# A change to a kernel

A Trainium2 kernel in Tile. Each change is traced through the code before it is run; then its result is given, and at the end why.

## The inputs

From the reference program:

~~~python
D_MODEL = 2048
BATCH = 1
SEQ = 256
DEPTH = 1
ATTN_WIDTH = D_MODEL // 2
HEAD_DIM_ATTN = 128
N_HEADS_ATTN = ATTN_WIDTH // HEAD_DIM_ATTN
DILATION_PATTERNS = ((128, 1), (512, 4), (2048, 16))
RET_WIDTH = D_MODEL // 2
N_HEADS_RET = 4
RET_V_DIM = RET_WIDTH // N_HEADS_RET
RET_QK_DIM = RET_V_DIM // 2
RET_CHUNK = 128
MIX_WIDTH = ATTN_WIDTH + RET_WIDTH
IN_SPLIT_SIZES = (ATTN_WIDTH, ATTN_WIDTH, ATTN_WIDTH, ATTN_WIDTH,
                  N_HEADS_RET * RET_QK_DIM, N_HEADS_RET * RET_QK_DIM, RET_WIDTH, RET_WIDTH)
IN_PROJ_WIDTH = sum(IN_SPLIT_SIZES)
IN_SPLIT_IDX = tuple(int(i) for i in np.cumsum(IN_SPLIT_SIZES)[:-1])
NORM_EPS = 1e-6
MASK_VALUE = -1e30
DEPTH_2 = 2
N_A = DEPTH_2 // 2
N_B = DEPTH_2 - N_A
A_QK_DIM = 128
A_V_DIM = 2 * A_QK_DIM
A_HEADS = D_MODEL // A_V_DIM
A_WIDTH = A_HEADS * A_V_DIM
B_HEAD_DIM = 128
B_HEADS = D_MODEL // B_HEAD_DIM
B_WIDTH = B_HEADS * B_HEAD_DIM
BLOCK = 128
NEG = -1e30
EPS = 1e-5
_drawn_inputs = setup_inputs
def setup_inputs(seed=0):
    out = dict(first_inputs(seed))
    for name, value in second_inputs(seed + 1).items():
        if name != "x":
            out[name + "_2"] = value
    return out
def setup_inputs(seed=0):
    import zlib
    import numpy as np
    out = dict(_drawn_inputs(seed))
    spreads = {}
    factors = {'norm_gain': 8.0,
     'b_ada': 3.62,
     'final_gain': 2.694,
     'b_mod_2': 5.839,
     'a_lam_k2_2': 8.0,
     'a_subln_g_2': 8.0,
     'kv_b_mod_2': 8.0}
    for name, (base, spread) in spreads.items():
        noise = np.random.default_rng([zlib.crc32(name.encode()), seed]).standard_normal(out[name].shape)
        drawn = base * np.exp(spread * noise) if base else spread * noise
        out[name] = __import__('jax').numpy.asarray(drawn.astype(out[name].dtype))
    for name, factor in factors.items():
        out[name] = (out[name] * factor).astype(out[name].dtype)
    return out
~~~

## The kernel

This version passes the check below. Parts that the changes do not touch are left out, as marked.

~~~python
import math
from contextlib import ExitStack
import concourse.bass as bass
import concourse.tile as tile
from concourse import mybir
from concourse.masks import make_identity
from concourse._compat import with_exitstack
F32 = mybir.dt.float32
F32R = mybir.dt.float32r
I32 = mybir.dt.int32
AF = mybir.ActivationFunctionType
ALU = mybir.AluOpType
AX = mybir.AxisListType
P = 128
S = 256
D = 2048
KT = 16
CW = 1024
NEG = -1e30
HUGE = 1e34
# ... lines 21 to 48 stand in the diff
    nc = tc.nc
    PSUM = bass.MemoryType.PSUM
    cst = ctx.enter_context(tc.tile_pool(name="cst", bufs=1))
    stp = ctx.enter_context(tc.tile_pool(name="stp", bufs=SPLIT_BUFS))
    hyp = ctx.enter_context(tc.tile_pool(name="hyp", bufs=HY_BUFS))
    blkp = ctx.enter_context(tc.tile_pool(name="blkp", bufs=15))
    tmp = ctx.enter_context(tc.tile_pool(name="tmp", bufs=2))
    drp = ctx.enter_context(tc.tile_pool(name="drp", bufs=1, space=bass.MemoryType.DRAM))
    pacc = ctx.enter_context(tc.tile_pool(name="pacc", bufs=4, space=PSUM))
    psd = ctx.enter_context(tc.tile_pool(name="psd", bufs=4, space=PSUM))
    pfree = {"ps": 4, "s": 4, "pT": 2, "bias": 2, "hy": HY_BUFS, "blk": 15}
    users = {}
    cnt = [0]
    def uid(s):
        cnt[0] += 1
        return f"{s}{cnt[0]}"
    def ptile():
        return psd.tile([P, 512], F32, tag="ps", name=uid("ps"))
    def blk():
        assert pfree["blk"] > 0
        pfree["blk"] -= 1
        return blkp.tile([P, CW], F32, tag="blk", name=uid("blk"))
    def need_blk(n_):
        return ("wait", lambda: pfree["blk"] >= n_)
    def done(name, n_, total):
        users[name] = users.get(name, 0) + 1
        if users[name] == total:
            pfree["blk"] += n_
    def t_(shape, tag, bufs=2, dt=F32):
        return tmp.tile(shape, dt, tag=tag, name=uid(tag), bufs=bufs)
    def c_(shape, name, dt=F32):
        return cst.tile(shape, dt, tag=name, name=name)
    V, AC, PE, GP = nc.vector, nc.scalar, nc.tensor, nc.gpsimd
    def mm(o, l, r, start, stop):
        PE.matmul(o, l, r, start=start, stop=stop, skip_group_check=True)
    def rsqrt(y, v, n):
        t = t_([P, n], "rsq")
        yi = y.bitcast(I32)
        V.tensor_scalar(yi, v.bitcast(I32), 1, None, op0=ALU.logical_shift_right)
        V.tensor_scalar(yi, yi, -1, 0x5F3759DF, op0=ALU.mult, op1=ALU.add)
        for _ in range(3):
            V.scalar_tensor_tensor(t, y, -0.5, y, op0=ALU.mult, op1=ALU.mult)
            V.tensor_tensor(t, t, v, op=ALU.mult)
            V.scalar_tensor_tensor(y, t, 1.5, y, op0=ALU.add, op1=ALU.mult)
    class Sched:
        def __init__(self):
            self.act, self.queue, self.width, self.freed = [], [], WIDTH, 0
        def add(self, gen, front=False):
            if front:
                self.act.insert(0, [gen, None])
            else:
                self.queue.append(gen)
# ... lines 101 to 135 left out
                return ptile() if arg == "ps" else True
# ... lines 137 to 148 left out
        def until(self, cond):
            n = 0
            while not cond():
                self.tick()
                n += 1
                assert n < 400, "stuck"
    sched = Sched()
    ready = set()
    def when(*keys):
        return ("wait", lambda: all(k in ready for k in keys))
    ident = c_([P, P], "ident")
    make_identity(nc, ident)
    ones = c_([P, P], "ones")
# ... lines 162 to 165 left out
    vc, v1, v2, v3 = c_([P, 32], "vc"), c_([P, 80], "v1"), c_([P, P], "v2"), c_([P, P], "v3")
    cth, cact = c_([P, 32], "cth"), c_([P, 32], "cact")
# ... lines 168 to 179 left out
        AC.activation(cth, vc, AF.Tanh, scale=0.5)
        V.scalar_tensor_tensor(cact, cth, 1.0, vc, op0=ALU.add, op1=ALU.mult)
        V.tensor_scalar(cact, cact, 0.5, None, op0=ALU.mult)
# ... lines 183 to 199 left out
        for i, nm in enumerate(("a_lam_q1_2", "a_lam_k1_2", "a_lam_q2_2", "a_lam_k2_2")):
# ... lines 201 to 207 left out
        return stp.tile([P, CW], F32, tag="raw", name=uid("raw"), bufs=RAW_BUFS)
    xT = c_([P, KT, S], "xT")
    ss = c_([P, 4], "ss")
    rst = c_([P, 512], "rst")
# ... lines 212 to 218 left out
        AC.activation(t, t, AF.Square, accum_out=ss[:, 2 * ti + hf : 2 * ti + hf + 1])
# ... lines 220 to 227 left out
    def broadcast_cols(cols, dst):
        nn = len(cols)
        dg = t_([P, 512], "s", 4)
        for i, c in enumerate(cols):
            V.tensor_scalar(dg[:, i * P : (i + 1) * P], ident, c, None, op0=ALU.mult)
        pb = ptile()
        mm(pb[:, 0 : nn * P], ones, dg[:, 0 : nn * P], True, True)
        AC.copy(dst[:, 0 : nn * P], pb[:, 0 : nn * P])
# ... lines 236 to 238 left out
        for _ in range(4):
# ... lines 240 to 261 left out
        for _ in range(4):
# ... lines 263 to 305 left out
        p_, n_ = shape
# ... lines 307 to 311 left out
        V.tensor_scalar(u, e, 2.0, None, op0=ALU.add)
        V.reciprocal(u, u)
        V.tensor_tensor(u, u, e, op=ALU.mult)
        V.tensor_tensor(e, u, u, op=ALU.mult)
# ... lines 316 to 319 left out
        V.tensor_tensor(w, w, u, op=ALU.mult)
        V.tensor_scalar(u, x, 0.0, None, op0=ALU.min)
# ... lines 322 to 324 left out
    subc = c_([P, 2], "subc")
# ... lines 326 to 338 left out
        V.tensor_scalar(afg, fgain, ALPHA, None, op0=ALU.mult)
# ... lines 340 to 351 left out
        V.tensor_scalar(lam, lam, LAM_INIT, None, op0=ALU.add)
    A1, B1 = c_([P, KT], "A1"), c_([P, KT], "B1")
    A2, B2 = c_([P, KT], "A2"), c_([P, KT], "B2")
    A3, B3 = c_([P, KT], "A3"), c_([P, KT], "B3")
    A4, B4 = c_([P, KT], "A4"), c_([P, KT], "B4")
    g1c, g2c = c_([P, KT], "g1c"), c_([P, KT], "g2c")
# ... lines 358 to 382 left out
        for kt in range(4 * i, 4 * i + 4):
# ... lines 384 to 403 left out
    def mod_ss(w, ccol, A, B, bshift, bscale, gain, beta, key, i):
        v = w.rearrange("(k p) (g n) -> k p g n", p=P, n=D)
        def src(kt):
            return v[kt, :, 0:2, i * 512 : (i + 1) * 512]
        return Slice(src, ccol, lambda sl: shift_scale(sl, i, A, B, bshift, bscale, gain, beta, (key, i)))
    def mod_gate(w, ccol, i, done, row=None):
# ... lines 410 to 414 left out
    ss1 = [mod_ss(w_ada, 0, A1, B1, lambda: bada[:, 0:16], lambda: bada[:, 16:32], lambda: ngain, None, "h1", i)
           for i in range(4)]
    ss2 = [mod_ss(wm0, 16, A2, B2, lambda: v2[:, 0:16], lambda: v2[:, 16:32], lambda: fgain, None, "h2", i)
           for i in range(4)]
    ss3 = [mod_ss(wkv, 16, A3, B3, lambda: v2[:, 96:112], lambda: v2[:, 112:128], lambda: v3[:, 0:16],
                  lambda: v3[:, 16:32], "h3", i) for i in range(4)]
    ss4 = [mod_ss(wm1, 16, A4, B4, lambda: v2[:, 48:64], lambda: v2[:, 64:80], lambda: v3[:, 0:16],
                  lambda: v3[:, 16:32], "h4", i) for i in range(4)]
    gt1 = [mod_gate(w_ada, 0, i, lambda sl, i=i: gate_cols(sl, i, g1c, lambda: bada[:, 32:48], "g1")) for i in range(2)]
    gt2 = [mod_gate(wm0, 16, i, lambda sl, i=i: gate_cols(sl, i, g2c, lambda: v2[:, 32:48], "g2")) for i in range(2)]
    gt3 = [mod_gate(wm1, 16, i, lambda sl, i=i: gate_rows(sl, i),
                    a["b_mod_2"][1:2, 2 * D + i * CW : 2 * D + (i + 1) * CW]) for i in range(2)]
    H = {}
    def hy_tile():
# ... lines 429 to 460 stand in the diff
        def more():
            rest()
            AC.activation(x, x, AF.Identity, bias=ab0[:, kt : kt + 1], scale=ag0[:, kt : kt + 1])
            ready.add(("xa", kt))
        return more
    makers = {"h1": make_h1, "h2": make_h2, "h3": make_h3, "h4": make_h4}
    def need_h(key, kt):
        if (key, kt) not in H:
            if key[0] == "h":
                sched.until(lambda: (key, kt) in ready)
                makers[key](kt)()
            else:
                sched.until(lambda: (key, kt) in H)
# ... lines 474 to 502 stand in the diff
            o = r.banks[0][:, 0:S]
            mm(o, hi[:, w], h[:, 0, :], ck.first and j == 0, False)
            mm(o, hi[:, w], h[:, 1, :], False, False)
            mm(o, lo[:, w], h[:, 0, :], False, ck.last and j == 7)
# ... lines 507 to 559 stand in the diff
            AC.activation(s[:, cs], s[:, cs], AF.Exp, bias=mx[:, i : i + 1], accum_out=sm[:, i : i + 1])
    def biased(s, pscore, bias, groups, mx):
        for cs, i in groups:
            V.tensor_tensor_reduce(s[:, cs], pscore[:, cs], bias[:, cs], 1.0, -3.0e38, ALU.add, ALU.max,
                                   mx[:, i : i + 1])
    FULL = [(slice(0, 256), 0), (slice(256, 512), 1)]
    CAUS = [(slice(0, 256), 0), (slice(256, 384), 1)]
    def gate_feat(kt_key, o, z):
        y = t_([P, S], "w1", W1)
        V.scalar_tensor_tensor(y, o, 0.5, z, op0=ALU.mult, op1=ALU.mult)
        hy = hy_tile()
        AC.copy(hy[:, 0, :], y)
        V.tensor_tensor(hy[:, 1, :], y, hy[:, 0, :].bitcast(F32), op=ALU.subtract)
        H[kt_key] = hy
    def dilated_head(h):
        yield when("dl", "ka", "qa")
        cs = slice((h % 4) * S, (h % 4 + 1) * S)
        q, k = T["qa"][h // 4][:, cs], T["ka"][h // 4][:, cs]
        sc = yield ("get", "ps")
        for ti in range(2):
# ... lines 580 to 622 left out
    def dilated_gate(h):
        yield when("za", ("dil", h))
        yield ("wait", lambda: pfree["hy"] > 0)
        cs = slice((h % 4) * S, (h % 4 + 1) * S)
# ... lines 627 to 632 left out
        for ti, o in ((0, o0), (1, o1)):
# ... lines 634 to 638 left out
        V.tensor_scalar(dst, dst, 0.5, None, op0=ALU.mult)
# ... lines 640 to 643 left out
        cs = slice(h * S, (h + 1) * S)
        q, k = T["qkr"][0][:, cs], T["qkr"][1][:, cs]
        sc = yield ("get", "ps")
# ... lines 647 to 656 left out
        V.tensor_tensor(w, w, s, op=ALU.add)
        yield
        V.scalar_tensor_tensor(s, sc, QS, w, op0=ALU.mult, op1=ALU.mult)
# ... lines 660 to 664 left out
        for ti in range(2):
# ... lines 666 to 674 left out
    def tok_gate(o, rs, z, keys, col):
        yield ("get", "s")
        y = t_([P, 512], "s", 4)
        for ti in range(2):
# ... lines 679 to 689 left out
        yield ("wait", lambda: pfree["hy"] > 1)
        for b in range(2):
            hy = hy_tile()
            src = tr[:, b * S : (b + 1) * S]
# ... lines 694 to 701 left out
        yield ("free", "ps")
    def ret_gate(h):
        yield when("zr", ("ret", h))
        cs = slice(h * S, (h + 1) * S)
        yield from tok_gate([T["qkr"][0][:, cs], T["qkr"][1][:, cs]], rs_ret[:, 2 * h : 2 * h + 2],
                            [T["zr"][0][:, cs], T["zr"][1][:, cs]], [("y1", 8 + 2 * h), ("y1", 9 + 2 * h)], None)
# ... lines 708 to 835 stand in the diff
    def causal_transpose(tr, s):
        for i, c in enumerate((256, 0, 128)):
            PE.transpose(tr[:, i * P : (i + 1) * P], s[:, c : c + P], ident)
    def diff_head(h):
        r_ = h // 4
        yield when(f"dq{r_}", f"dk{r_}", "cz", "cols")
        hh = h % 4
# ... lines 843 to 858 left out
        for m in range(2):
            for cs, i in CAUS:
                AC.activation(s[m][:, cs], s[m][:, cs], AF.Exp, bias=mx[:, 2 * m + i : 2 * m + i + 1],
                              scale=slope, accum_out=sm[:, 2 * m + i : 2 * m + i + 1])
        V.reciprocal(sm, sm)
        V.tensor_scalar(sm[:, 2:4], sm[:, 2:4], lam, None, op0=ALU.mult)
        for cs, i in CAUS:
# ... lines 866 to 883 left out
        cs = slice(hh * S, (hh + 1) * S)
        mm(ov[:, 0:S], pT[:, 0:P], v[0][:, cs], True, True)
        mm(ov[:, S : 2 * S], pT[:, P : 2 * P], v[0][:, cs], True, False)
        mm(ov[:, S : 2 * S], pT[:, 2 * P : 3 * P], v[1][:, cs], False, True)
        done(f"dv{r_}", 2, 4)
        yield ("free", "pT")
        yield
        rows_rms(ov, rs_dif[:, 2 * h : 2 * h + 2], 1e-5, S, qs_[:, base : base + S], qs_[:, base + S : base + 2 * S])
        yield ("free", "ps")
# ... lines 893 to 914 stand in the diff
    def evac_zf(r):
        sched.until(lambda: pfree["blk"] >= 1)
        ft["t"] = blk()
# ... lines 918 to 927 stand in the diff
        logsig(lf, zfs, [16, S])
        V.tensor_tensor_scan(F, ones[0:16, 0:1].to_broadcast([16, S]), lf, 0.0, op0=ALU.mult, op1=ALU.add)
        V.tensor_scalar(lf, F, -1.0, None, op0=ALU.mult)
        nc.sync.dma_start(fdr, lf)
        yield
        pt = yield ("get", "ps")
        for ti in range(2):
            PE.transpose(pt[:, ti * 16 : (ti + 1) * 16], F[:, ti * P : (ti + 1) * P], ident[0:16, 0:16])
        yield
        V.tensor_copy(Fc.rearrange("p t h -> p (t h)"), pt[:, 0:32])
        yield ("free", "ps")
# ... lines 939 to 946 stand in the diff
        yield ("get", "bias")
        nf = t_([P, S], "w1", W1)
        nc.sync.dma_start(nf, fdr[h, :].partition_broadcast(P))
        bias = t_([P, 384], "bias")
        yield
        AC.activation(bias[:, 0:256], nf, AF.Identity, bias=Fc[:, 1, h : h + 1])
        AC.activation(bias[:, 256:384], nf[:, 0:P], AF.Identity, bias=Fc[:, 0, h : h + 1])
        hh = h % 8
        cs = slice((hh % 4) * S, (hh % 4 + 1) * S)
        q, k = T[f"fq{r_}"][hh // 4][:, cs], T[f"fk{r_}"][hh // 4][:, cs]
        sc = yield ("get", "ps")
# ... lines 958 to 988 left out
        done(f"fv{r_}", 2, 8)
        yield ("free", "pT")
        yield
        AC.copy(q, ov[:, 0:S])
        yield ("free", "ps")
# ... lines 994 to 1005 stand in the diff
        yield ("wait", lambda: all(("xa", kt) in ready for kt in range(KT)) and "late" in ready)
        for i in range(2):
            for ti in range(2):
                yield need_blk(1)
                xk[ti, i] = blk()
# ... lines 1011 to 1026 left out
    def evac_out(rng_i):
        def f(r):
            sched.until(lambda: ("g3", rng_i) in ready and ("xk", rng_i) in ready)
            for b in range(4):
                ti, hf = b // 2, b % 2
                cs = slice(hf * 512, (hf + 1) * 512)
                t = t_([P, 512], "th")
                x = xk[ti, rng_i][:, cs]
                V.tensor_tensor(t, r.banks[b], gbc[rng_i][:, cs], op=ALU.mult)
                V.tensor_tensor(x, x, t, op=ALU.add)
                V.bn_stats(bst[:, ti, rng_i * 2 + hf, :], x)
                if rng_i == 1 and hf == 1:
                    finish(ti)
# ... lines 1040 to 1056 left out
    for i in range(2):
        add_range(a["b_w_out_2"][0], i * CW, list(range(KT)), "tok", "y3", evac_out(i))
    gpos["end"] = len(gi)
    plan = []
    def spread(slices, g0, g1):
# ... lines 1062 to 1076 stand in the diff
    n_ = 0
    for kt in range(KT):
        stream.append(("M", ss1[0], kt))
        if kt == 1:
            stream.append(("D", load_1))
            stream.append(("F", use_1))
# ... lines 1083 to 1089 left out
    for g, ck in enumerate(gi):
# ... lines 1091 to 1094 left out
        if g == 4:
            stream.append(("D", load_2))
            stream.append(("F", lambda: sched.add(columns(), front=True)))
    assert p_ == len(plan)
    dma_at = [0]
    use_at = [0]
    prepped = [-1]
# ... lines 1102 to 1108 stand in the diff
            if it[0] in "DF":
                if it[0] == "D":
                    it[1]()
                dma_at[0] += 1
                continue
            if held[0] == RAW_BUFS:
                break
            t = raw()
            held[0] += 1
            if it[0] == "X":
                nc.sync.dma_start(t, xw[:, it[1], it[2] * CW : (it[2] + 1) * CW])
# ... lines 1120 to 1162 stand in the diff
            it[1]()
            return
        t = raws.pop(i)
        if it[0] == "X":
# ... lines 1167 to 1188 stand in the diff
            lo = stp.tile([P, CW], F32R, tag="lo", name=uid("lo"))
            if ck.kind == "zf":
                src = t[:, 0:128].rearrange("p (k n) -> p k n", k=8)
                hv = hi.rearrange("p (k n) -> p k n", k=8)[:, :, 0:16]
                lv = lo.rearrange("p (k n) -> p k n", k=8)[:, :, 0:16]
# ... lines 1194 to 1197 left out
            else:
                AC.copy(hi, t)
                rest = begin_h(g - LEAD) if g >= LEAD else []
# ... lines 1201 to 1224 left out
    for h in range(8):
        sched.add(diff_gate(h))
    sched.add(forget())
    for h in range(16):
        sched.add(fox_head(h))
    for h in range(16):
# ... lines 1231 to 1237 stand in the diff
        drop.setdefault(g, []).append(key)
# ... lines 1239 to 1248 stand in the diff
        if g == gpos["o3"] - 16:
# ... lines 1250 to 1258 stand in the diff
            r.evac(r)
        sched.tick()
_INS = ["x", "c", "norm_gain", "w_ada", "b_ada", "w_in", "w_out", "ret_decay_logit_f", "ret_decay_logit_b",
        "final_gain", "c_2", "w_mod_2", "b_mod_2", "ln_g_2", "ln_b_2", "a_w_in_2", "a_w_out_2", "a_lam_q1_2",
        "a_lam_k1_2", "a_lam_q2_2", "a_lam_k2_2", "a_subln_g_2", "kv_w_mod_2", "kv_b_mod_2", "kv_w_2", "kv_b_f_2",
# ... lines 1264 to 1280 left out
~~~

## The check

Each version is built for the chip and then run in the instruction-level simulator with its race detector on. The run must end, and the outputs must be finite and agree with the reference within bounds. A version can fail by a data race, a semaphore race, a deadlock, NaN or inf, wrong values, a read of memory that it has not written, or a refusal by the build. The simulator fills memory that was never written with NaN and refuses most reads of bytes that still belong to an earlier tile. Tile gives a tile its slot at its first write; tiles of one tag take their slots in the order in which the code first writes them, while other ready work may be reordered; a deadlock over slots is found when the kernel is built. The race detector takes semaphore waits and drains, with what follows from them, as order. Queue order serves between TensorE's matmuls and transposes, except in the row-tile case below; on another engine it does not order a compute instruction's write after an earlier compute instruction's read, whatever the distance. It also counts as data races, when nothing orders them, two engines on one PSUM bank and 32-partition quadrant, reads included; two matmuls from different row tiles of one tiling mode into one bank and quadrant; and two Pool instructions in which different Q7 cores both read or both write the same 16 partitions, the cores being counted from each operand's start partition. A wait on an engine's compute instruction covers its earlier compute instructions. Most reads of SBUF or PSUM bytes last written under another tensor's name are refused, padding included.

## Change 1, to the kernel above

~~~diff
--- before.py
+++ after.py
@@ -21,28 +21,43 @@
 QS = 128.0 ** -0.5
 ALPHA = 4.0 ** 0.25
 LAM_INIT = 0.8 - 0.6 * math.exp(0.0)
-RAW_BUFS = 7
+RAW_BUFS = 8
 SPLIT_BUFS = 3
 HY_BUFS = 18
 LEAD = 2
-PE_SLICES = lambda ss1, gt1, ss2, gt2, ss3, ss4: []
 WIDTH = 4
 W1 = 5
 HLEAD = 2
-PE_LAG = -1
-PHASES2, NPH2 = ((0, 8), (8, 16)), 4
-PHASES = ((0, 4), (4, 8), (8, 16))
+SEGS1 = ((range(7), 0, 4), (range(7), 4, 8), (range(7), 8, 16))
+SEGS2 = ((range(4), 0, 8), (range(4), 8, 16), (range(4, 8), 0, 16))
+SEGS3 = ((range(4), 0, 16),)
+SEGS4 = ((range(4), 0, 16),)
+PLAN = (("ss1", 1, 4, "p", 0, "p", 52), ("gt1", 0, 2, "p", 56, "p", 98), ("ss2", 0, 2, "p", 98, "a", -5),
+        ("ss2", 2, 4, "a", 0, "a", 28), ("gt2", 0, 2, "a", 32, "a", 60), ("ss3", 0, 4, "a", 60, "b", -16),
+        ("ss4", 0, 1, "b", -16, "b", -4), ("ss4", 1, 4, "b", 4, "b2", -4), ("gt3", 0, 1, "b2", 8, "o3", -4),
+        ("gt3", 1, 2, "o3", 0, "o3", 20))
+WIDTH = 4
+W1 = 5
+HLEAD = 2
+SEGS1 = ((range(7), 0, 4), (range(7), 4, 8), (range(7), 8, 16))
+SEGS2 = ((range(4), 0, 8), (range(4), 8, 16), (range(4, 8), 0, 16))
+SEGS3 = ((range(4), 0, 16),)
+SEGS4 = ((range(4), 0, 16),)
+PLAN = (("ss1", 1, 4, "p", 0, "p", 52), ("gt1", 0, 2, "p", 56, "o1", 10), ("ss2", 0, 2, "o1", -4, "a", -5),
+        ("ss2", 2, 4, "a", 0, "a", 28), ("gt2", 0, 2, "a", 32, "a", 60), ("ss3", 0, 4, "a", 60, "b", -16),
+        ("ss4", 0, 1, "b", -16, "b", -4), ("ss4", 1, 4, "b", 4, "b2", -4), ("gt3", 0, 1, "b2", 8, "o3", -4),
+        ("gt3", 1, 2, "o3", 0, "o3", 20))
 class Slice:
     def __init__(self, src, ccol, done, row=None):
         self.src, self.ccol, self.done, self.row = src, ccol, done, row
         self.acc = None
-        self.pe = False
 class Chunk:
-    def __init__(self, src, kt, rng, first, last, kind):
-        self.src, self.kt, self.rng, self.first, self.last, self.kind = src, kt, rng, first, last, kind
+    def __init__(self, src, kts, rng, first, last, kind):
+        self.src, self.kts, self.rng, self.first, self.last, self.kind = src, kts, rng, first, last, kind
+        self.width = CW // len(kts)
 class Range:
-    def __init__(self, kind, evac, act):
-        self.kind, self.evac, self.act = kind, evac, act
+    def __init__(self, kind, evac, act, nb):
+        self.kind, self.evac, self.act, self.nb = kind, evac, act, nb
         self.banks = None
 @with_exitstack
 def two_block_kernel(ctx: ExitStack, tc: tile.TileContext, a: dict, out: bass.AP):
@@ -429,32 +444,39 @@
         assert pfree["hy"] > 0
         pfree["hy"] -= 1
         return hyp.tile([P, 2, S], F32R, tag="hy", name=uid("hy"))
-    def affine_split(key, t, A, B, kt):
+    def affine_split(key, t, A, B, kt, fast=False):
         h = hy_tile()
         hf = t_([P, S], "w1", W1)
         H[key, kt] = h
+        sc, bi = A[:, kt : kt + 1], B[:, kt : kt + 1]
         def rest():
-            AC.activation(hf, t, AF.Identity, bias=B[:, kt : kt + 1], scale=A[:, kt : kt + 1])
-            AC.copy(h[:, 0, :], hf)
+            if fast:
+                AC.activation(h[:, 0, :], t, AF.Identity, bias=bi, scale=sc)
+            AC.activation(hf, t, AF.Identity, bias=bi, scale=sc)
+            if not fast:
+                AC.copy(h[:, 0, :], hf)
             V.tensor_tensor(h[:, 1, :], hf, h[:, 0, :].bitcast(F32), op=ALU.subtract)
         return rest
     def make_h1(kt):
         t = t_([P, S], "w1", W1)
         V.tensor_tensor(t, xT[:, kt, :], rst[:, 0:S], op=ALU.mult)
         return affine_split("h1", t, A1, B1, kt)
-    def make_h2(kt):
+    def make_h2(kt, rs=None):
         t = t_([P, S], "w1", W1)
-        V.tensor_tensor(t, xT[:, kt, :], rst[:, 0:S], op=ALU.mult)
-        rest = affine_split("h2", t, A2, B2, kt)
+        V.tensor_tensor(t, xT[:, kt, :], rst[:, 0:S] if rs is None else rs, op=ALU.mult)
+        rest = affine_split("h2", t, A2, B2, kt, rs is not None)
         def more():
             rest()
             AC.activation(xT[:, kt, :], t, AF.Copy, scale=afg[:, kt : kt + 1])
         return more
-    def make_h3(kt):
+    def center_h3(kt):
+        V.tensor_tensor(xT[:, kt, :], xT[:, kt, :], rst[:, S : 2 * S], op=ALU.add)
+    def make_h3(kt, rs=None):
         x = xT[:, kt, :]
-        V.tensor_tensor(x, x, rst[:, 0:S], op=ALU.mult)
-        V.tensor_tensor(x, x, rst[:, S : 2 * S], op=ALU.add)
-        return affine_split("h3", x, A3, B3, kt)
+        if rs is None:
+            center_h3(kt)
+        V.tensor_tensor(x, x, rst[:, 0:S] if rs is None else rs, op=ALU.mult)
+        return affine_split("h3", x, A3, B3, kt, rs is not None)
     def make_h4(kt):
         x = xT[:, kt, :]
         rest = affine_split("h4", x, A4, B4, kt)
@@ -474,29 +496,37 @@
     def begin_h(g):
         rest = []
         for c2 in gi[g : g + 1 + HLEAD]:
-            k2 = (c2.rng.act, c2.kt)
-            if c2.kind != "zf" and k2[0] == stage[0] and k2 not in H and k2 in ready and pfree["hy"] > 0 and len(rest) < 2:
-                rest.append(makers[k2[0]](c2.kt))
+            for kt in c2.kts:
+                k2 = (c2.rng.act, kt)
+                if (c2.kind != "zf" and k2[0] == stage[0] and k2 not in H and k2 in ready and pfree["hy"] > 0
+                        and len(rest) < 2):
+                    rest.append(makers[k2[0]](kt))
         return rest
     def mm_feat(r, ck, hi, lo):
-        h = H[r.act, ck.kt]
-        for f in range(8):
-            o = r.banks[f // 2][:, (f % 2) * S : (f % 2 + 1) * S]
-            w = slice(f * P, (f + 1) * P)
-            mm(o, hi[:, w], h[:, 0, :], ck.first and f % 2 == 0, False)
-            mm(o, hi[:, w], h[:, 1, :], False, False)
-            mm(o, lo[:, w], h[:, 0, :], False, ck.last)
+        for j, kt in enumerate(ck.kts):
+            h = H[r.act, kt]
+            for f in range(ck.width // P):
+                o = r.banks[f // 2][:, (f % 2) * S : (f % 2 + 1) * S]
+                w = slice(j * ck.width + f * P, j * ck.width + (f + 1) * P)
+                mm(o, hi[:, w], h[:, 0, :], ck.first and j == 0 and f % 2 == 0, False)
+                mm(o, hi[:, w], h[:, 1, :], False, False)
+                mm(o, lo[:, w], h[:, 0, :], False, ck.last and kt == ck.kts[-1])
     def mm_tok(r, ck, hi, lo):
-        h = H[r.act, ck.kt]
-        for b in range(4):
-            tk = slice((b // 2) * P, (b // 2 + 1) * P)
-            w = slice((b % 2) * 512, (b % 2 + 1) * 512)
-            mm(r.banks[b], h[:, 0, tk], hi[:, w], ck.first, False)
-            mm(r.banks[b], h[:, 0, tk], lo[:, w], False, False)
-            mm(r.banks[b], h[:, 1, tk], hi[:, w], False, ck.last)
+        n_ = min(ck.width, 512)
+        for j, kt in enumerate(ck.kts):
+            h = H[r.act, kt]
+            for ti in range(2):
+                tk = slice(ti * P, (ti + 1) * P)
+                for c in range(ck.width // n_):
+                    e = (ti * ck.width + c * n_) // 512
+                    o0 = (ti * ck.width + c * n_) % 512
+                    o = r.banks[e][:, o0 : o0 + n_]
+                    w = slice(j * ck.width + c * n_, j * ck.width + (c + 1) * n_)
+                    mm(o, h[:, 0, tk], hi[:, w], ck.first and j == 0 and o0 == 0, False)
+                    mm(o, h[:, 0, tk], lo[:, w], False, False)
+                    mm(o, h[:, 1, tk], hi[:, w], False, ck.last and kt == ck.kts[-1])
     def mm_zf(r, ck, hi, lo):
-        for j in range(8):
-            kt = ck.kt + j
+        for j, kt in enumerate(ck.kts):
             need_h(r.act, kt)
             h = H[r.act, kt]
             w = slice(j * P, (j + 1) * P)
@@ -507,53 +537,50 @@
     stream = []
     gi = []
     stage = [""]
-    def add_range(w, c0, kts, kind, act, evac):
-        r = Range(kind, evac, act)
-        for n_, kt in enumerate(kts):
-            gi.append(Chunk(w[kt * P : (kt + 1) * P, c0 : c0 + CW], kt, r, n_ == 0, n_ == len(kts) - 1, kind))
-    def store_copy(slots, scale=1.0, key=None):
-        def f(r):
-            for b in range(4):
-                AC.activation(slots[b // 2][:, (b % 2) * 512 : (b % 2 + 1) * 512], r.banks[b], AF.Copy, scale=scale)
-            if key:
-                ready.add(key)
-        return f
+    def add_range(w, c0, kts, kind, act, evac, per=1):
+        n_ = CW // per
+        r = Range(kind, evac, act, 4 // per)
+        wv = w.rearrange("(k p) n -> p k n", p=P)
+        for i in range(0, len(kts), per):
+            k = kts[i : i + per]
+            gi.append(Chunk(wv[:, k[0] : k[0] + per, c0 : c0 + n_], k, r, i == 0, i + per == len(kts), kind))
+    def add_segs(w, ranges, segs, act, evac):
+        for idx, k0, k1 in segs:
+            for i in idx:
+                name, c0, kind, scale = ranges[i]
+                add_range(w, c0, list(range(k0, k1)), kind, act, evac(name, scale, k0 == 0, k1 == KT))
     def gate_bank(dst):
         th = t_([P, 512], "th")
         AC.activation(th, dst, AF.Tanh, scale=0.5)
         V.scalar_tensor_tensor(dst, th, 1.0, dst, op0=ALU.add, op1=ALU.mult)
     T = {}
     w_in = a["w_in"][0]
-    R1 = [("ka", 1024, "feat", 1.0), ("qa", 0, "feat", QS), ("va", 2048, "tok", 1.0), ("qkr", 4096, "feat", 1.0),
+    QS2 = [QS * 2.0 ** (h + 1) for h in range(8)]
+    R1 = [("ka", 1024, "feat", 1.0), ("qa", 0, "feat", QS2), ("va", 2048, "tok", 1.0), ("qkr", 4096, "feat", 1.0),
           ("vr", 5120, "tok", 1.0), ("za", 3072, "feat", 1.0), ("zr", 6144, "tok", 1.0)]
-    def evac1(name, ph, scale):
+    def proj_evac(name, scale, first, last):
         def f(r):
-            if ph == 0:
+            if first:
                 sched.until(lambda: pfree["blk"] >= 2)
                 T[name] = [blk(), blk()]
-            n_ = 512 if scale == 1.0 else S
-            for e in range(4 * 512 // n_):
-                b, o = e * n_ // 512, e * n_ % 512
-                c = e * n_ % CW
+            n_ = 512 if not isinstance(scale, list) else 2048 // len(scale)
+            for e in range(2048 // n_):
+                b, o, c = e * n_ // 512, e * n_ % 512, e * n_ % CW
                 src, dst = r.banks[b][:, o : o + n_], T[name][b // 2][:, c : c + n_]
-                sc = scale if scale == 1.0 else scale * 2.0 ** (e + 1)
-                if ph == 0:
+                sc = scale[e] if isinstance(scale, list) else scale
+                if first:
                     AC.activation(dst, src, AF.Copy, scale=sc)
                 elif sc != 1.0:
                     V.scalar_tensor_tensor(dst, src, sc, dst, op0=ALU.mult, op1=ALU.add)
                 else:
                     V.tensor_tensor(dst, src, dst, op=ALU.add)
-            if ph == len(PHASES) - 1:
-                if name[0] == "z":
-                    for b in range(4):
-                        gate_bank(T[name][b // 2][:, (b % 2) * 512 : (b % 2 + 1) * 512])
+                if last and name[0] in "zg" and (o + n_) % 512 == 0:
+                    gate_bank(T[name][b // 2][:, (b % 2) * 512 : (b % 2 + 1) * 512])
+            if last:
                 ready.add(name)
         return f
-    gpos = {}
-    for ph, (k0, k1) in enumerate(PHASES):
-        gpos["p", ph] = len(gi)
-        for name, c0, kind, scale in R1:
-            add_range(w_in, c0, list(range(k0, k1)), kind, "h1", evac1(name, ph, scale))
+    gpos = {"p": 0}
+    add_segs(w_in, R1, SEGS1, "h1", proj_evac)
     def softmax_tail(s, groups, mx, sm, base=0):
         V.tensor_scalar(mx, mx, -1.0, None, op0=ALU.mult)
         for cs, i in groups:
@@ -708,128 +735,161 @@
         done("qkr", 2, 4)
         done("zr", 2, 4)
     sums = {}
-    def residual(r, rng_i, g, b):
-        k0 = rng_i * 8 + 2 * b
-        for j in range(2):
-            x = xT[:, k0 + j, :]
-            V.scalar_tensor_tensor(x, r.banks[b][:, j * S : (j + 1) * S], g[:, k0 + j : k0 + j + 1], x,
-                                   op0=ALU.mult, op1=ALU.add)
-        return xT[:, k0 : k0 + 2, :], k0 == 0
+    def residual(r, k0, g):
+        for b in range(r.nb):
+            for j in range(2):
+                k = k0 + 2 * b + j
+                x = xT[:, k, :]
+                V.scalar_tensor_tensor(x, r.banks[b][:, j * S : (j + 1) * S], g[:, k : k + 1], x,
+                                       op0=ALU.mult, op1=ALU.add)
+    def pair(k0, b):
+        return xT[:, k0 + 2 * b : k0 + 2 * b + 2, :].rearrange("p k t -> p (k t)")
+    def diag(dst, col, on_act=False):
+        if on_act:
+            AC.activation(dst, ident, AF.Copy, scale=col)
+        else:
+            V.tensor_scalar(dst, ident, col, None, op0=ALU.mult)
     def token_cols(Sx, o, first=True, last=True, zero=True):
         for ti in range(2):
             for j in range(2):
                 mm(o[:, ti * P : (ti + 1) * P], Sx[:, j * S + ti * P : j * S + (ti + 1) * P], ones,
                    first and ti == 0 and j == 0 and zero, last and j == 1)
-    def evac_rms(rng_i):
+    def evac_rms(k0):
+        last = k0 == KT - 2
         def f(r):
-            sched.until(lambda: ("g1", rng_i) in ready)
-            if rng_i == 0:
-                sched.until(lambda: pfree["blk"] >= 1)
+            sched.until(lambda: ("g1", k0 // 8) in ready)
+            residual(r, k0, g1c)
+            if k0 == 0:
                 sums["s2"] = blk()[:, 0:512]
+                sched.add(more(r), front=True)
+                return
             S2 = sums["s2"]
-            if rng_i == 1:
+            if last:
                 po = ptile()
                 token_cols(S2, po, True, False)
-            for b in range(4):
-                x, first = residual(r, rng_i, g1c, b)
-                xf = x.rearrange("p k t -> p (k t)")
-                if rng_i == 1:
-                    sq = t_([P, 512], "s", 4)
-                    AC.activation(sq, xf, AF.Square)
-                    token_cols(sq, po, False, b == 3)
-                elif first:
+                sq = t_([P, 512], "s", 4)
+                AC.activation(sq, pair(k0, 0), AF.Square)
+                token_cols(sq, po, False, True)
+                v = c_([P, 2], "vv1")
+                y = c_([P, 2], "rr1")
+                V.tensor_scalar(v, po[:, 0:256:128], 1.0 / D, 1e-6, op0=ALU.mult, op1=ALU.add)
+                rsqrt(y, v, 2)
+                dg = t_([P, 512], "s", 4)
+                diag(dg[:, 0:P], y[:, 0:1])
+                diag(dg[:, P:S], y[:, 1:2], True)
+                pb = ptile()
+                mm(pb[:, 0:S], ones, dg[:, 0:S], True, True)
+                for kt in range(2):
+                    if ("h2", kt) in ready:
+                        makers["h2"](kt, pb[:, 0:S])()
+                AC.copy(rst[:, 0:S], pb[:, 0:S])
+                pfree["blk"] += 1
+            else:
+                sched.add(more(r), front=True)
+        def more(r):
+            S2 = sums["s2"]
+            for b in range(r.nb):
+                yield
+                xf = pair(k0, b)
+                if k0 == 0 and b == 0:
                     AC.activation(S2, xf, AF.Square)
                 else:
                     sq = t_([P, 512], "th")
                     AC.activation(sq, xf, AF.Square)
                     V.tensor_tensor(S2, S2, sq, op=ALU.add)
-            if rng_i == 1:
-                v = c_([P, 2], "vv1")
-                y = c_([P, 2], "rr1")
-                V.tensor_scalar(v, po[:, 0:256:128], 1.0 / D, 1e-6, op0=ALU.mult, op1=ALU.add)
-                rsqrt(y, v, 2)
-                broadcast_cols([y[:, 0:1], y[:, 1:2]], rst)
-                pfree["blk"] += 1
         return f
-    def evac_ln(rng_i):
+    def evac_ln(k0):
+        last = k0 == KT - 2
         def f(r):
-            sched.until(lambda: ("g2", rng_i) in ready)
-            if rng_i == 0:
-                sched.until(lambda: pfree["blk"] >= 2)
+            sched.until(lambda: ("g2", k0 // 8) in ready and (k0 == 0 or "m0" in ready))
+            residual(r, k0, g2c)
+            if k0 == 0:
+                t = blk()
                 sums["m0"] = blk()[:, 0:S]
-                t = blk()
                 sums["s1"], sums["s2"] = t[:, 0:512], t[:, 512:1024]
+            if not last:
+                sched.add(more(r), front=True)
+                return
+            S1, S2 = sums["s1"], sums["s2"]
+            po = ptile()
+            token_cols(S1, po, True, False)
+            token_cols(S2, po[:, 256:512], True, False, False)
+            xf = pair(k0, 0)
+            sq = t_([P, 512], "s", 4)
+            AC.activation(sq, xf, AF.Square)
+            token_cols(xf, po, False, True)
+            token_cols(sq, po[:, 256:512], False, True)
+            md = c_([P, 2], "md")
+            v = c_([P, 2], "vv2")
+            y = c_([P, 2], "rr2")
+            w = c_([P, 2], "ww2")
+            V.tensor_scalar(md, po[:, 0:256:128], -1.0 / D, None, op0=ALU.mult)
+            dg = t_([P, 512], "s", 4)
+            pb = [ptile(), ptile()]
+            for i in range(2):
+                diag(dg[:, S + i * P : S + (i + 1) * P], md[:, i : i + 1], True)
+            mm(pb[0][:, 0:S], ones, dg[:, S : 2 * S], True, True)
+            AC.copy(rst[:, S : 2 * S], pb[0][:, 0:S])
+            V.tensor_tensor(w, md, md, op=ALU.mult)
+            V.tensor_scalar(v, po[:, 256:512:128], 1.0 / D, 1e-5, op0=ALU.mult, op1=ALU.add)
+            V.tensor_tensor(v, v, w, op=ALU.subtract)
+            rsqrt(y, v, 2)
+            diag(dg[:, 0:P], y[:, 0:1])
+            diag(dg[:, P:S], y[:, 1:2], True)
+            mm(pb[1][:, 0:S], ones, dg[:, 0:S], True, True)
+            first = [kt for kt in range(2) if ("h3", kt) in ready]
+            for kt in first:
+                center_h3(kt)
+            for kt in first:
+                makers["h3"](kt, pb[1][:, 0:S])()
+            AC.copy(rst[:, 0:S], pb[1][:, 0:S])
+            pfree["blk"] += 2
+        def more(r):
             m0, S1, S2 = sums["m0"], sums["s1"], sums["s2"]
-            if rng_i == 1:
-                po = ptile()
-                token_cols(S1, po, True, False)
-                token_cols(S2, po[:, 256:512], True, False, False)
-            for b in range(4):
-                x, first = residual(r, rng_i, g2c, b)
-                if first:
-                    pm = ptile()
-                    for j in range(2):
-                        mm(pm[:, 0:S], ones, xT[:, j, :], j == 0, j == 1)
-                    AC.activation(m0, pm[:, 0:S], AF.Copy, scale=1.0 / S)
-                V.tensor_tensor(x, x, m0[:, None, :].to_broadcast([P, 2, S]), op=ALU.subtract)
-                xf = x.rearrange("p k t -> p (k t)")
-                if rng_i == 1:
-                    sq = t_([P, 512], "s", 4)
-                    AC.activation(sq, xf, AF.Square)
-                    token_cols(xf, po, False, b == 3)
-                    token_cols(sq, po[:, 256:512], False, b == 3)
-                elif first:
+            sub = lambda xf: V.tensor_tensor(xf.rearrange("p (k t) -> p k t", k=2),
+                                             xf.rearrange("p (k t) -> p k t", k=2),
+                                             m0[:, None, :].to_broadcast([P, 2, S]), op=ALU.subtract)
+            if k0 == 0:
+                yield
+                yield
+                pm = yield ("get", "ps")
+                for j in range(2):
+                    mm(pm[:, 0:S], ones, xT[:, j, :], j == 0, j == 1)
+                yield
+                AC.activation(m0, pm[:, 0:S], AF.Copy, scale=1.0 / S)
+                yield ("free", "ps")
+                yield
+                for b in range(4):
+                    sub(pair(8, b))
+                    if b % 2:
+                        yield
+                ready.add("m0")
+            for b in range(r.nb):
+                yield
+                xf = pair(k0, b)
+                if k0 == 0:
+                    sub(xf)
+                if k0 == 0 and b == 0:
                     V.tensor_copy(S1, xf)
                     AC.activation(S2, xf, AF.Square)
                 else:
                     sq = t_([P, 512], "th")
                     AC.activation(sq, xf, AF.Square)
                     V.tensor_tensor(S1, S1, xf, op=ALU.add)
+                    yield
                     V.tensor_tensor(S2, S2, sq, op=ALU.add)
-            if rng_i == 1:
-                md = c_([P, 2], "md")
-                v = c_([P, 2], "vv2")
-                y = c_([P, 2], "rr2")
-                w = c_([P, 2], "ww2")
-                V.tensor_scalar(md, po[:, 0:256:128], 1.0 / D, None, op0=ALU.mult)
-                V.tensor_tensor(w, md, md, op=ALU.mult)
-                V.tensor_scalar(v, po[:, 256:512:128], 1.0 / D, 1e-5, op0=ALU.mult, op1=ALU.add)
-                V.tensor_tensor(v, v, w, op=ALU.subtract)
-                rsqrt(y, v, 2)
-                V.scalar_tensor_tensor(w, md, -1.0, y, op0=ALU.mult, op1=ALU.mult)
-                broadcast_cols([y[:, 0:1], y[:, 1:2], w[:, 0:1], w[:, 1:2]], rst)
-                pfree["blk"] += 2
         return f
+    def add_out(w, act, evac):
+        add_range(w, 0, list(range(KT)), "feat", act, evac(0))
+        for k0 in (8, 10, 12, 14):
+            add_range(w, k0 * P, list(range(KT)), "feat", act, evac(k0), 4)
     gpos["o1"] = len(gi)
-    for i in range(2):
-        add_range(a["w_out"][0], i * CW, list(range(KT)), "feat", "y1", evac_rms(i))
+    add_out(a["w_out"][0], "y1", evac_rms)
     wa = a["a_w_in_2"][0]
-    def evac2(name, kind, scale=1.0, first=True, last=True):
-        def f(r):
-            if first:
-                sched.until(lambda: pfree["blk"] >= 2)
-                T[name] = [blk(), blk()]
-            for b in range(4):
-                dst = T[name][b // 2][:, (b % 2) * 512 : (b % 2 + 1) * 512]
-                sc = scale[b] if isinstance(scale, list) else scale
-                if first:
-                    AC.activation(dst, r.banks[b], AF.Copy, scale=sc)
-                else:
-                    V.scalar_tensor_tensor(dst, r.banks[b], sc, dst, op0=ALU.mult, op1=ALU.add)
-                if kind == "z":
-                    gate_bank(dst)
-            if last:
-                ready.add(name)
-        return f
     gpos["a"] = len(gi)
-    QS2 = [QS * 2.0 ** (h + 1) for h in range(8)]
-    R2 = [("v0", 4096, "tok", 1.0), ("v1", 5120, "tok", 1.0), ("q0", 0, "feat", QS2[0:4]), ("k0", 2048, "feat", 1.0),
-          ("q1", 1024, "feat", QS2[4:8]), ("k1", 3072, "feat", 1.0), ("g0", 6144, "tok", 1.0), ("g1", 7168, "tok", 1.0)]
-    for k0, k1 in PHASES2:
-        for name, c0, kind, scale in R2[0:NPH2]:
-            add_range(wa, c0, list(range(k0, k1)), kind, "h2", evac2("d" + name, "", scale, k0 == 0, k1 == KT))
-    for name, c0, kind, scale in R2[NPH2:]:
-        add_range(wa, c0, list(range(KT)), kind, "h2", evac2("d" + name, "z" if name[0] == "g" else "", scale))
+    R2 = [("dv0", 4096, "tok", 1.0), ("dv1", 5120, "tok", 1.0), ("dq0", 0, "feat", QS2[0:4]), ("dk0", 2048, "feat", 1.0),
+          ("dq1", 1024, "feat", QS2[4:8]), ("dk1", 3072, "feat", 1.0), ("gd0", 6144, "tok", 1.0), ("gd1", 7168, "tok", 1.0)]
+    add_segs(wa, R2, SEGS2, "h2", proj_evac)
     def causal_scores(sc, q, k):
         mm(sc[:, 0:256], q[:, P : 2 * P], k, True, True)
         mm(sc[:, 256:384], q[:, 0:P], k[:, 0:P], True, True)
@@ -893,22 +953,21 @@
         ready.add(("dif", h))
     def diff_gate(h):
         r_, hh = h // 4, h % 4
-        yield when(f"dg{r_}", ("dif", h))
+        yield when(f"gd{r_}", ("dif", h))
         base = (hh % 2) * 512
         o = T[f"dq{r_}"][hh // 2]
         cs = slice(hh * S, (hh + 1) * S)
         yield from tok_gate([o[:, base : base + S], o[:, base + S : base + 2 * S]], rs_dif[:, 2 * h : 2 * h + 2],
-                            [T[f"dg{r_}"][0][:, cs], T[f"dg{r_}"][1][:, cs]], [("y2", 2 * h), ("y2", 2 * h + 1)], subc)
+                            [T[f"gd{r_}"][0][:, cs], T[f"gd{r_}"][1][:, cs]], [("y2", 2 * h), ("y2", 2 * h + 1)], subc)
         done(f"dq{r_}", 2, 4)
-        done(f"dg{r_}", 2, 4)
+        done(f"gd{r_}", 2, 4)
     gpos["o2"] = len(gi)
-    for i in range(2):
-        add_range(a["a_w_out_2"][0], i * CW, list(range(KT)), "feat", "y2", evac_ln(i))
+    add_out(a["a_w_out_2"][0], "y2", evac_ln)
     kvw = a["kv_w_2"]
     wb = a["b_w_in_2"][0]
     gpos["b"] = len(gi)
-    for name, c0, kind in (("fv0", 2048, "tok"), ("fv1", 3072, "tok"), ("fk0", 0, "feat"), ("fk1", 1024, "feat")):
-        add_range(kvw, c0, list(range(KT)), kind, "h3", evac2(name, ""))
+    R3 = [("fv0", 2048, "tok", 1.0), ("fv1", 3072, "tok", 1.0), ("fk0", 0, "feat", 1.0), ("fk1", 1024, "feat", 1.0)]
+    add_segs(kvw, R3, SEGS3, "h3", proj_evac)
     Fc = c_([P, 2, 16], "Fc")
     ft = {}
     fdr = drp.tile([16, S], F32, tag="fdr", name="fdr")
@@ -918,10 +977,10 @@
         zfs = ft["t"][0:16, 0:S]
         AC.activation(zfs, r.banks[0][0:16, 0:S], AF.Identity, bias=bfc)
         ready.add("zf")
-    rz = Range("zf", evac_zf, "h3")
+    rz = Range("zf", evac_zf, "h3", 1)
     kvz = kvw.rearrange("(k p) n -> p k n", p=P)
     for j in range(2):
-        gi.append(Chunk(kvz[:, 8 * j : 8 * j + 8, 4096:4112], 8 * j, rz, j == 0, j == 1, "zf"))
+        gi.append(Chunk(kvz[:, 8 * j : 8 * j + 8, 4096:4112], list(range(8 * j, 8 * j + 8)), rz, j == 0, j == 1, "zf"))
     def forget():
         yield when("zf")
         zfs, F, lf = (ft["t"][0:16, i * S : (i + 1) * S] for i in range(3))
@@ -939,8 +998,8 @@
         pfree["blk"] += 1
         ready.add("F")
     gpos["b2"] = len(gi)
-    for name, c0, scale in (("fq0", 0, QS), ("fq1", 1024, QS), ("fg0", 2048, 1.0), ("fg1", 3072, 1.0)):
-        add_range(wb, c0, list(range(KT)), "feat", "h4", evac2(name, "z" if name[1] == "g" else "", scale))
+    R4 = [("fq0", 0, "feat", QS), ("fq1", 1024, "feat", QS), ("gf0", 2048, "feat", 1.0), ("gf1", 3072, "feat", 1.0)]
+    add_segs(wb, R4, SEGS4, "h4", proj_evac)
     def fox_head(h):
         r_ = h // 8
         yield when("F", f"fq{r_}", f"fk{r_}")
@@ -994,12 +1053,12 @@
         ready.add(("fox", h))
     def fox_gate(h):
         r_, hh = h // 8, h % 8
-        yield when(f"fg{r_}", ("fox", h))
+        yield when(f"gf{r_}", ("fox", h))
         yield ("wait", lambda: pfree["hy"] > 0)
         cs = slice((hh % 4) * S, (hh % 4 + 1) * S)
-        gate_feat(("y3", h), T[f"fq{r_}"][hh // 4][:, cs], T[f"fg{r_}"][hh // 4][:, cs])
+        gate_feat(("y3", h), T[f"fq{r_}"][hh // 4][:, cs], T[f"gf{r_}"][hh // 4][:, cs])
         done(f"fq{r_}", 2, 8)
-        done(f"fg{r_}", 2, 8)
+        done(f"gf{r_}", 2, 8)
     xk = {}
     lnr = {}
     def tok_residual():
@@ -1062,15 +1121,9 @@
         items = [(sl, kt) for sl in slices for kt in range(KT)]
         for n_, it in enumerate(items):
             plan.append((g0 + (g1 - g0) * n_ / len(items), it))
-    for sl in PE_SLICES(ss1, gt1, ss2, gt2, ss3, ss4):
-        sl.pe = True
-    spread(ss1[1:4], gpos["p", 0], gpos["p", 2] - 4)
-    spread(gt1 + ss2[0:2], gpos["p", 2], gpos["a"] - 5)
-    spread(ss2[2:4], gpos["a"], gpos["a"] + 28)
-    spread(gt2 + ss3 + ss4[0:1], gpos["a"] + 32, gpos["b"] - 6)
-    spread(ss4[1:4], gpos["b"] + 4, gpos["b2"] - 4)
-    spread(gt3[0:1], gpos["b2"] + 8, gpos["o3"] - 4)
-    spread(gt3[1:2], gpos["o3"], gpos["o3"] + 24)
+    sls = {"ss1": ss1, "ss2": ss2, "ss3": ss3, "ss4": ss4, "gt1": gt1, "gt2": gt2, "gt3": gt3}
+    for nm, i0, i1, g0, o0, g1, o1 in PLAN:
+        spread(sls[nm][i0:i1], gpos[g0] + o0, gpos[g1] + o1)
     plan.sort(key=lambda t: t[0])
     stream.append(("D", load_c))
     stream.append(("F", use_c))
@@ -1102,7 +1155,6 @@
     raws = {}
     parts = {}
     held = [0]
-    late_mm = []
     def issue():
         while dma_at[0] < len(stream):
             it = stream[dma_at[0]]
@@ -1120,43 +1172,19 @@
             elif it[0] == "M":
                 s_ = it[1].src(it[2])
                 nc.sync.dma_start(t.rearrange("p (g n) -> p g n", n=s_.shape[-1]) if len(s_.shape) == 3 else t, s_)
-            elif it[1].kind == "zf":
-                nc.sync.dma_start(t[:, 0:128].rearrange("p (k n) -> p k n", k=8), it[1].src)
             else:
-                nc.sync.dma_start(t, it[1].src)
+                n_ = it[1].src.shape
+                nc.sync.dma_start(t[:, 0 : n_[1] * n_[2]].rearrange("p (k n) -> p k n", k=n_[1]), it[1].src)
             raws[dma_at[0]] = t
             dma_at[0] += 1
-    def mod_pe(sl, kt, t):
-        if sl.acc is None:
-            sched.until(lambda: pfree["ps"] > 0)
-            pfree["ps"] -= 1
-            sl.bank = ptile()
-            sl.acc = True
-            V.memset(sl.bank, 0.0)
-        c = cact[:, sl.ccol + kt : sl.ccol + kt + 1]
-        for hf in range(2):
-            g = 2 * (kt % 2) + hf
-            mm(sl.bank[32 * g : 32 * g + 1, :], c, t[:, hf * 512 : (hf + 1) * 512], kt < 2, kt >= KT - 2)
+    def mod_done(sl):
+        yield from sl.done(sl)
         held[0] -= 1
-        if kt == KT - 1:
-            sched.add(mod_pe_done(sl), front=True)
-    def mod_pe_done(sl):
-        yield
-        yield ("get", "bias")
-        sl.acc = t_([P, 512], "bias")
-        AC.copy(sl.acc, sl.bank)
-        yield ("free", "ps")
-        yield
-        yield from sl.done(sl)
-        yield ("free", "bias")
+        issue()
     def consume():
         i = use_at[0]
         use_at[0] += 1
         it = stream[i]
-        while it[0] in "XMG" and i not in raws:
-            assert late_mm
-            mod_pe(*late_mm.pop(0)[1:])
-            issue()
         if it[0] == "D":
             return
         if it[0] == "F":
@@ -1167,22 +1195,21 @@
             use_x(t, it[1], it[2])
         elif it[0] == "M":
             sl, kt = it[1], it[2]
-            if sl.pe:
-                late_mm.append((prepped[0] + PE_LAG, sl, kt, t))
-                issue()
-                return
             if kt == 0:
-                sl.acc = tmp.tile([P, CW], F32, tag="acc", name=uid("acc"), bufs=2)
+                sl.acc = tmp.tile([P, CW], F32, tag="acc", name=uid("acc"), bufs=1)
                 if sl.row is not None:
                     GP.memset(sl.acc, 0.0)
                     GP.dma_start(sl.acc[0:1, :], sl.row)
             c = cact[:, sl.ccol + kt : sl.ccol + kt + 1]
             if kt == 0 and sl.row is None:
                 V.tensor_scalar(sl.acc, t, c, None, op0=ALU.mult)
+            elif kt < KT - 1:
+                V.scalar_tensor_tensor(sl.acc, t, c, sl.acc, op0=ALU.mult, op1=ALU.add)
             else:
-                V.scalar_tensor_tensor(sl.acc, t, c, sl.acc, op0=ALU.mult, op1=ALU.add)
-            if kt == KT - 1:
-                sched.add(sl.done(sl), front=True)
+                V.scalar_tensor_tensor(t, t, c, sl.acc, op0=ALU.mult, op1=ALU.add)
+                sl.acc = t
+                sched.add(mod_done(sl), front=True)
+                return
         else:
             ck, g = it[1], it[2]
             hi = stp.tile([P, CW], F32R, tag="hi", name=uid("hi"))
@@ -1231,7 +1258,7 @@
         sched.add(fox_gate(h))
     last_use = {}
     for g, ck in enumerate(gi):
-        for kt in range(ck.kt, ck.kt + (8 if ck.kind == "zf" else 1)):
+        for kt in ck.kts:
             last_use[ck.rng.act, kt] = g
     drop = {}
     for key, g in last_use.items():
@@ -1239,10 +1266,6 @@
     for g, ck in enumerate(gi):
         while prepped[0] < min(g + LEAD, len(gi) - 1):
             consume()
-        while len(late_mm) > 1 and late_mm[1][0] <= g:
-            for _ in range(2):
-                mod_pe(*late_mm.pop(0)[1:])
-            issue()
         r = ck.rng
         if r.act[0] == "h":
             stage[0] = r.act
@@ -1250,9 +1273,10 @@
             ready.add("late")
             sched.add(tok_residual(), front=True)
         if ck.kind != "zf":
-            need_h(r.act, ck.kt)
+            for kt in ck.kts:
+                need_h(r.act, kt)
         if r.banks is None:
-            r.banks = [pacc.tile([P, 512], F32, tag="acc", name=uid("pa")) for _ in range(1 if ck.kind == "zf" else 4)]
+            r.banks = [pacc.tile([P, 512], F32, tag="acc", name=uid("pa")) for _ in range(r.nb)]
         mms[ck.kind](r, ck, *parts.pop(g))
         pfree["hy"] += len(drop.get(g, ()))
         if ck.last:
~~~

### Trace

1. Hunks in order.
- Constants: `RAW_BUFS` 7 to 8; `PLAN`, `SEGS1..4` are bound, most of them twice; `PHASES` and `PE_SLICES` go.
- `Chunk` holds a list `kts` and a `width`; `Range` gets a bank count `nb`.
- `affine_split`, `make_h2`, `make_h3` gain a path reading a PSUM row scale; `center_h3` is new.
- `begin_h`, `mm_feat`, `mm_tok`, `mm_zf` loop over `ck.kts`.
- `add_range(per)`, `add_segs`, `proj_evac` replace the evac functions.
- `evac_rms`, `evac_ln` are split into a residual, a generator `more`, and a last part at k0 = 14; `add_out` is new.
- `dg*`, `fg*` become `gd*`, `gf*`.
- The plan comes from `PLAN`; `issue` uses one DMA form for weight chunks; the PE path is removed.
- Tag `acc` in `tmp` goes from 2 bufs to 1; the last step writes into the raw tile, and `mod_done` gives up `held` later.
- Bank allocation uses `r.nb`.

2. Matmul flags. `add_out` gives one range of 8 column tiles (per 1, width 1024, 4 banks) and four ranges with per 4 (width 256, 1 bank). For width 256, `f` is 0, 1, both in `r.banks[0]`; start is set only for `ck.first and j == 0 and f % 2 == 0`, the first matmul in that bank. The Trainium skill's PSUM page says that `first_mm` clears the bits of the whole bank on the written quadrants, and later groups overwrite where the bit is clear. So f = 1 overwrites its own columns first, then accumulates. The weight slice for j = 3, f = 1 is 896..1024, inside the 1024 loaded columns. `mm_tok` runs only at width 1024: `n_` = 512, `o0` = 0, `e` = 2·ti + c, the old bank order. This is sound.

3. `proj_evac`. A list of 8 gives `n_` = 256, e = 0..7; a list of 4 gives 512. `T[name][b // 2]` at `c = e * n_ % CW` stays in the 1024 columns. For a scalar QS (`fq0`) first and last hold together, so the copy branch is used. Gating fires for names starting with z or g, after the final addition. `ka`, `va`, `fk0` do not match, and the renamed `gd0`, `gf0` do; `when(f"gd{r_}")` and `when(f"gf{r_}")` wait on the same names.

4. RMS sums. At k0 = 0 `sums["s2"]` is a fresh block; `more` first writes it by `AC.activation(S2, xf, AF.Square)` at b = 0, then adds. Ranges 8, 10, 12 each add one pair. Could the last part read S2 before the addition of range 12 is written? A range with per 4 has four chunks and each main-loop turn ends in `sched.tick()`, while `more` for nb = 1 needs one yield at the front of the list. The printed cadence leaves room; the middle of `Sched` is left out. `pb` in PSUM is read by VectorE as the only PSUM input of `tensor_tensor`, which is legal.

5. LN sums. k0 = 0 allocates two blocks, `more` writes m0 and then subtracts it from tiles 8..15, which range 0 does not own. Do the residuals of ranges 8..14 come after? Their evac waits for `"m0" in ready`, and subtraction and addition commute. The k0 = 0 tiles are subtracted in the b loop. `w`, `md`, `y` are written before use. This closes.

6. Plan positions. The second `PLAN` binding is the effective one: `("gt1", 0, 2, "p", 56, "o1", 10), ("ss2", 0, 2, "o1", -4, "a", -5)`. Chunks before o1: 7·4 + 7·4 + 7·8 = 112, so o1 = 112. `add_out` adds 16 + 4·4 = 32, so a = 144. Then gt1 spreads 32 items over 56..122, a step of 2.0625; ss2[0:2] spreads 32 items over 108..139, a step of 0.96875. The first binding would have ended gt1 and started ss2 both at "p" 98; the second overlaps them. `plan.sort(key=lambda t: t[0])` therefore interleaves gt1[1] with ss2[0].

7. The interleaving by hand. gt1[1] is n = 16..31: kt 10 at 109.625, kt 11 at 111.69, kt 12 at 113.75, kt 13 at 115.81, kt 14 at 117.875, kt 15 at 119.94. ss2[0] kt 0 is at 108, kt 1 at 108.97, ..., kt 12 at 119.625. So 13 items of ss2[0] precede the final item of gt1[1]. In the old plan `spread(gt1 + ss2[0:2], ...)` put them one after the other.

8. What this does to tag `acc`. `if kt == 0: sl.acc = tmp.tile([P, CW], F32, tag="acc", ..., bufs=1)`. Its first write for ss2[0] is `V.tensor_scalar(sl.acc, t, c, ...)`. At that point gt1[1]'s tile still occupies the only slot, and it is read and written by the steps kt 10..14 and read by the kt 15 step `V.scalar_tensor_tensor(t, t, c, sl.acc, ...)`, all later in the code. The slot is released only after every accessor. So ss2[0] kt 0 has to wait for gt1[1] kt 15.

9. Can reordering save it? In this kernel `tc.manual_schedule()` keeps VectorE's steps in code order; suppose even so that gt1[1] kt 10 onwards might run while ss2[0] kt 0 waits. But each needs its raw tile, and the raw tiles of one tag are first written in code order over 8 slots. The raws of ss2[0] kt 0, 1, 2, ... are read only by steps that chain through the blocked accumulator, so none is released. Raws for gt1 and for weight chunks may come and go, but by position 114.8 eight raws of ss2[0] (kt 0 at 108 to kt 7 at 114.78) stand in all 8 slots. The raw of gt1[1] kt 13 (115.81) then has no slot, and kt 15 can never run. One cycle is: acc slot, gt1[1] kt 15, a raw slot, ss2[0] kt 0, acc slot; in VectorE's code order it closes without the raw slot. It closes on any order. The stream-building loop that merges the plan with the chunks is left out in part, but `assert p_ == len(plan)` shows that it walks the sorted plan.

10. Does the Python trace hide it? `held` falls at trace time for ordinary steps, so `issue` keeps tracing DMAs; its count of 8 concerns tracing, not the slot releases. The moved decrement in `mod_done` concerns only kt 15. Nothing here orders gt1[1] ahead of ss2[0].

11. Other overlaps. ss1 ends at 52 and gt1 begins at 56; gt2 and ss3 meet at a + 60; ss3 and ss4[0:1] meet at b − 16; the rest are disjoint. Only gt1 with ss2 clashes. In-place `t` as output and input of the same VectorE step is elementwise at equal addresses, and its tile is read by `sl.done` before `held` falls.

12. Weighing: the matmul, evac and sum changes show no fault. The accumulators of two interleaved slices share a single slot, which forms a slot cycle for certain from the printed numbers. Such a cycle is found while the kernel is built, ahead of any race or value check. The forecast is a deadlock.

Verdict before the run: it deadlocks (chance of passing: 5 in 100).

### Result

The version deadlocked.

~~~text
DeadlockException: Deadlock detected!
Tile acc730_4062 (needed by I-4063, InstTensorScalarPtr from kernel.py::1205) is waiting for a slot of tag 'acc' of pool 'tmp' (bufs=1); all of that tag's slots are held by acc576_3278.
Tile raw731_4064 (needed by I-4065, InstDMACopy from kernel.py::1177) is waiting for a slot of tag 'raw' of pool 'stp' (bufs=8); all of that tag's slots are held by raw678_3816, raw680_3849, raw683_3855, raw691_3907, raw713_3995, raw716_4001, raw728_4045, raw729_4060.
If the tiles on a line above must be live at the same time, raise bufs= for their tag or give some of them another tag.
  line 1300, in kernel: with tile.TileContext(nc) as tc:
~~~

## Trying a fix

Steps 8 and 9 found it: acc730 (ss2[0]) needs the only acc slot, held by acc576 (gt1[1]), while raw731 finds eight raw slots taken. The slice intervals must not overlap. Ending gt1 at "o1" - 4 supplies that without another buffer.

~~~diff
--- before.py
+++ after.py
@@ -44,5 +44,5 @@
 SEGS3 = ((range(4), 0, 16),)
 SEGS4 = ((range(4), 0, 16),)
-PLAN = (("ss1", 1, 4, "p", 0, "p", 52), ("gt1", 0, 2, "p", 56, "o1", 10), ("ss2", 0, 2, "o1", -4, "a", -5),
+PLAN = (("ss1", 1, 4, "p", 0, "p", 52), ("gt1", 0, 2, "p", 56, "o1", -4), ("ss2", 0, 2, "o1", -4, "a", -5),
         ("ss2", 2, 4, "a", 0, "a", 28), ("gt2", 0, 2, "a", 32, "a", 60), ("ss3", 0, 4, "a", 60, "b", -16),
         ("ss4", 0, 1, "b", -16, "b", -4), ("ss4", 1, 4, "b", 4, "b2", -4), ("gt3", 0, 1, "b2", 8, "o3", -4),
~~~

With o1 = 112, the last gt1 item moves to 106.375 and ss2 still begins at 108, so acc576's successor starts only after its last reader in code order. All other PLAN intervals are already disjoint. No tile is added, so space is unchanged, and g1 is ready earlier. The remaining risk is a second fault behind the deadlock, such as a race or value error in the new residual generators or the longer hold on raw tiles. Chance of passing: 82 in 100.

The patched version passed the check.

The run shows that ending gt1 before ss2[0] begins removes the deadlock while `acc` has one slot. It does not show that every overlap would deadlock, so "The slice intervals must not overlap" is stricter than the rule: what matters while `acc` has one slot is whether steps that still use the older accumulator stand behind the newer one's first step in VectorE's code order. The message names no slices, but the patch moves only gt1's items, and gt1 with ss2[0:2] was the only overlap in the plan, so its pass bears out that `acc576` is gt1[1] and `acc730` is ss2[0]. Given up are the overlap and gt1's spread up to "o1" + 10. The single `acc` slot, the eight raw slots and `mod_done` stay.

## Why change 1 failed

The deciding rule is Tile's slot behaviour, as the check describes it and the message shows it: a new tile is first written only once a slot of its tag is free, and a slot is free only after every accessor of its earlier tile. Before the change, `bufs=2` and `spread(gt1 + ss2[0:2], ...)`, which ran the slices in sequence, protected these lines.

On a chip. The build stops while the instructions are being ordered, so no program exists and nothing reaches a chip.

The trace in hindsight. Right cause. Steps 6 to 8 decided it, and their recounted numbers hold. Step 1 has a slip without effect: `PLAN` and `SEGS1` to `SEGS4` are all bound twice, not most of them.

Step 9 is right that later raws cannot get a slot; its "eight raws of ss2[0] (kt 0 at 108 to kt 7 at 114.78) stand in all 8 slots" belongs to its supposition that VectorE's steps might run out of code order, and is not the state in which this build stopped. `issue` stops at `held[0] == RAW_BUFS`, so when ss2[0] kt 0 is consumed, the raw of kt 7 has not been asked for: weight chunks, gt1 items and ss2[0] items alternate, about 17 of them between 108 and 114.78. The eight holders in the message are all numbered before `acc730`, and the refused raw directly after it.

"It closes on any order" in step 9 rests on that count, made for the order it supposes. In this build too, raw tiles are first written in code order, so every raw after the refused `raw731` waits behind it, and the raw of gt1[1] kt 15, at 119.94, is among them. The message does not say which items own the eight held raws, nor why those that belong to other work did not come free. Step 4 rested on the left-out middle of `Sched`; the patched version keeps that code and passed, which settles its doubt for the check.

To carry over. When a change cuts a tag's `bufs` and also moves work in a plan, compute the start and end positions of every tile of that tag and count how many are live at once. Check which later loads the release of the first one depends on.
